# A change to a kernel

A Trainium2 kernel in Tile for eight cores. Each change is traced through the code before it is run; then its result is given, and at the end why.

## The inputs

From the reference program:

~~~python
D_MODEL = 1024
BATCH = 1
SEQ = 2048
DEPTH = 1
GRID_W = 64
CTX_LEN = 256
N_FOURIER_GROUPS = 4
FOURIER_GROUP_DIM = 128
FOURIER_WIDTH = N_FOURIER_GROUPS * FOURIER_GROUP_DIM
NA_HEADS = 8
HEAD_DIM = 64
NA_WIDTH = NA_HEADS * HEAD_DIM
IN_WIDTH = FOURIER_WIDTH + 3 * NA_WIDTH
WIN_ROWS = 8
WIN_COLS = 16
N_BRANCHES = 2
D_FF = 4 * D_MODEL
ROPE_THETA = 10000.0
NORM_EPS = 1e-6
N_MOD = 6
kernel_name = "hybrid_fourier_natten_dit_block"
_drawn_inputs = setup_float32
def setup_float32(seed: int = 0) -> dict:
    key = jax.random.key(0)
    ks = jax.random.split(key, 20)
    nrm = lambda k, shape, s: jax.random.normal(k, shape, jnp.float32) * s
    return {
        "x": nrm(ks[0], (BATCH, SEQ, D_MODEL), 1.0),
        "c": nrm(ks[1], (BATCH, D_MODEL), 1.0),
        "ctx": nrm(ks[2], (BATCH, CTX_LEN, D_MODEL), 1.0),
        "c_ctx": nrm(ks[3], (D_MODEL,), 1.0),
        "w_ada": nrm(ks[4], (DEPTH, D_MODEL, N_MOD * D_MODEL), D_MODEL ** -0.5),
        "b_ada": nrm(ks[5], (DEPTH, N_MOD * D_MODEL), 0.02),
        "norm1_g": 1.0 + nrm(ks[6], (DEPTH, D_MODEL), 0.02),
        "norm2_g": 1.0 + nrm(ks[7], (DEPTH, D_MODEL), 0.02),
        "w_in": nrm(ks[8], (DEPTH, D_MODEL, IN_WIDTH), D_MODEL ** -0.5),
        "q_norm_g": 1.0 + nrm(ks[9], (DEPTH, HEAD_DIM), 0.02),
        "k_norm_g": 1.0 + nrm(ks[10], (DEPTH, HEAD_DIM), 0.02),
        "rpb": nrm(ks[11], (DEPTH, NA_HEADS, 2 * WIN_ROWS - 1, 2 * WIN_COLS - 1), 0.1),
        "w_branch_gate": nrm(ks[12], (DEPTH, D_MODEL, N_BRANCHES * D_MODEL), D_MODEL ** -0.5),
        "w_fourier_out": nrm(ks[13], (DEPTH, FOURIER_WIDTH, D_MODEL), FOURIER_WIDTH ** -0.5),
        "w_attn_out": nrm(ks[14], (DEPTH, NA_WIDTH, D_MODEL), NA_WIDTH ** -0.5),
        "w_out": nrm(ks[15], (DEPTH, D_MODEL, D_MODEL), D_MODEL ** -0.5),
        "w_mlp1": nrm(ks[16], (DEPTH, D_MODEL, D_FF), D_MODEL ** -0.5),
        "w_mlp2": nrm(ks[17], (DEPTH, D_FF, D_MODEL), D_FF ** -0.5),
    }
def setup_float32(seed=0):
    import zlib
    import numpy as np
    out = dict(_drawn_inputs(seed))
    spreads = {}
    factors = {'norm1_g': 8.0, 'norm2_g': 3.38, 'q_norm_g': 8.0, 'k_norm_g': 8.0, 'rpb': 8.0}
    for name, (base, spread) in spreads.items():
        noise = np.random.default_rng([zlib.crc32(name.encode()), seed]).standard_normal(out[name].shape)
        drawn = base * np.exp(spread * noise) if base else spread * noise
        out[name] = __import__('jax').numpy.asarray(drawn.astype(out[name].dtype))
    for name, factor in factors.items():
        out[name] = (out[name] * factor).astype(out[name].dtype)
    return out
def setup_inputs():
    return {k: jnp.asarray(v).astype(jnp.bfloat16) for k, v in setup_float32(0).items()}
~~~

## The kernel

This version passes the check below. Parts that the changes do not touch are left out, as marked.

~~~python
import itertools
import numpy as np
import concourse.bass as bass
from concourse import mybir
BF = mybir.dt.bfloat16
F16 = mybir.dt.float16
F32 = mybir.dt.float32
ALU = mybir.AluOpType
AF = mybir.ActivationFunctionType
KB = 1024
GROUPS = [list(range(8))]
ENGINES = {getattr(mybir.EngineType, e) for e in ("PE", "SP", "Pool", "DVE", "Activation")}
def input_shard_spec():
    eight = ("core_a", "core_b", "hbm")
    return {
        "ctx": (None, eight, None),
        "rpb": (None, eight, None, None),
        "w_ada": (None, eight, None),
        "c": (None, eight),
        "c_ctx": (eight,),
    }
def _tables():
    p = np.arange(128)
    ident = np.eye(128, dtype=np.float16)
# ... lines 25 to 55 left out
def kernel(tc, ins, outs):
# ... lines 57 to 72 left out
    with (
        tc.sbuf_pool(name="sb", bufs=1) as pool,
        tc.psum_pool(name="ps", bufs=1) as pp,
        tc.tile_pool(name="dr", bufs=1, space=bass.MemoryType.DRAM) as dpool,
        tc.manual_schedule(engines=ENGINES),
    ):
        cnt = [0]
        def S(name, shape, dt, off):
            cnt[0] += 1
            return pool.tile(shape, dt, name=f"{name}_{cnt[0]}", offset=int(off * KB))
        def mm(shape, dt=F32):
            return pp.tile(shape, dt, name="mm", tag="mm", bufs=3)
        def big(shape, dt=F32):
            return pp.tile(shape, dt, name="big", tag="big", bufs=2)
        def aux(shape, dt=F32):
            return pp.tile(shape, dt, name="aux", tag="aux", bufs=1)
        def after(inst, other, why):
            tc.add_manual_dep(
                inst.ins, other.ins.name,
                mybir.DependencyInfo(mybir.DependencyClass.Sync, mybir.DependencyReason.DATA), reason=why,
            )
        chain = []
        def load(dst, src, behind=None):
            d = nc.sync.dma_start(out=dst, in_=src)
            if behind is not None:
                after(d, behind, "the exchange goes first")
            elif len(chain) >= 2:
                after(d, chain[-2], "short DMA queue")
            chain.append(d)
            return d
# ... lines 103 to 106 left out
        vtok = S("vtok", [128, 18, 64], F16, 177)
        vcr = S("vcr", [32, 8, 64], F16, 57.75)
        th = S("th", [128, 16, 256], F16, 181.5)
        cst = S("cst", [128, 512], F16, 189.5)
        ident, block, rtab, ones = (cst[:, 128 * i : 128 * i + 128] for i in range(4))
        msk = S("msk", [128, 640], F16, 190.5)
        colmask, inner = msk[:, 0:64], msk[:, 64:640]
# ... lines 114 to 131 left out
        epsb = S("epsb", [128, 2], F32, sm + 1.25)
        nmx = S("nmx", [128, 16], F32, sm + 1.3125)
        rsum = S("rsum", [128, 32], F32, sm + 1.375)
        gn_r = S("gn_r", [64, 128], BF, sm + 1.5)
        gq_r = S("gq_r", [8, 16], BF, sm + 1.75)
# ... lines 137 to 162 left out
        def warm(n):
            for _ in range(n):
                j = warmed[0] % 4
                nc.tensor.matmul(
                    pk[j // 2][:, j % 2], lhsT=zero[:, 0:128], rhs=zero[:], start=warmed[0] < 4, stop=False
                )
                warmed[0] += 1
# ... lines 170 to 172 left out
        with tc.collective(
            replica_groups=GROUPS,
            shared_outs=[
                ad1in[:, 0:8], ad2in[:, 0:8], kT[:], vtok[:, 0:16], vcr[:], qT[:], pall[:], yfr[:], yrecv[:]
            ],
            sems=9,
        ) as cc:
            s_ad1, s_ad2, s_k, s_q, s_v, s_c, s_p, s_f, s_y = cc.sems
            nc.scalar.activation(out=cE[:], in_=cT[:], func=AF.Exp, scale=-1.0)
            nc.vector.tensor_scalar(out=cE[:], in0=cE[:], scalar1=1.0, scalar2=None, op0=ALU.add)
            nc.vector.reciprocal(out=cE[:], in_=cE[:])
            nc.vector.tensor_tensor(out=sT[:], in0=cE[:], in1=cT[:], op=ALU.mult)
            sq = S("sq", [128, 1024], F16, 130)
# ... lines 186 to 188 left out
            def mean(c, src, out_):
                nc.vector.tensor_tensor_reduce(
                    out=out_, in0=src, in1=src, scale=1.0 / 1024, scalar=1e-6, op0=ALU.mult, op1=ALU.add, accum_out=c
                )
            def half(c, src, pn):
                nc.scalar.activation(
                    out=sq[0:pn, 0:512], in_=src[:, 512:1024], func=AF.Square, scale=1.0 / 32,
                    accum_out=st[0:pn, 3 + c : 4 + c],
                )
                mean(st[0:pn, c : c + 1], src[:, 0:512], sqx[0:pn, 0:512])
            def log(c, pn, more):
                nc.scalar.activation(out=st[0:pn, c : c + 1], in_=st[0:pn, c : c + 1], func=AF.Ln, bias=more)
            def root(c, pn):
                nc.scalar.activation(out=st[0:pn, c : c + 1], in_=st[0:pn, c : c + 1], func=AF.Exp, scale=-0.5)
            half(2, ct, 32)
            grep = S("grep", [8, 8, 16], BF, 61)
# ... lines 205 to 217 left out
            nc.vector.tensor_scalar(
                out=dg[:], in0=ident[0:32, 0:32], scalar1=st[0:32, 2:3], scalar2=None, op0=ALU.mult
            )
            log(0, 128, st[:, 3:4])
            root(0, 128)
            pg = aux([128, 72])
            warm(4)
            nc.tensor.matmul(pg[:, 0:64], lhsT=gn_r[:], rhs=ident[0:64, 0:64], start=True, stop=True)
            nc.tensor.matmul(
                pg[:, 64:72], lhsT=grep[:].rearrange("p a b -> p (a b)"), rhs=ident[0:8, 0:8], start=True, stop=True
            )
            nc.scalar.copy(
                ad1in[:, 8].rearrange("p (m c) -> p m c", c=2), pg[:, 16:32].unsqueeze(2).to_broadcast([128, 16, 2])
            )
            log(1, 128, st[:, 4:5])
            nc.scalar.copy(gn[:], pg[:, 0:64])
            root(1, 128)
            def scaled_x(t, cs_):
                nc.vector.tensor_scalar(
                    out=xh[:, t, cs_], in0=xt[:, t, cs_], scalar1=st[:, t : t + 1], scalar2=None, op0=ALU.mult
                )
            wperm, tabs = {}, {}
            for g, off in ((2, 32), (1, 40)):
                wperm[g] = S("wperm", [128, 8, 4, 8, 16], BF, off)
            def permute(g, ks, copy=nc.vector.tensor_copy):
                for k in ks:
                    copy(
                        wperm[g][:, k].rearrange("p j h i -> p h j i"),
                        win[g][:, k].rearrange("p (h j i) -> p h j i", h=8, j=4),
                    )
            scaled_x(0, slice(0, 1024))
            permute(2, (4,))
            scaled_x(1, slice(512, 1024))
            load(win[2][:, 6:8], w_in[:, 6:8, 1024:1536], behind=ad1_ready)
            chain.append(nc.sync.dma_start(out=win[2][:, 0:4], in_=w_in[:, 0:4, 1024:1536]))
# ... lines 253 to 258 left out
            rpd = dpool.tile([15, 128], BF, name="rpd")
# ... lines 260 to 274 left out
            warm(2)
            nc.scalar.activation(out=xh[:, 1, 0:512], in_=xt[:, 1, 0:512], func=AF.Copy, scale=st[:, 1:2])
            px = [mm([128, 4, 256], F16) for _ in range(2)]
            pc = mm([128, 8, 32])
            def flip_in(t, ks):
                for k in ks:
                    nc.tensor.transpose(
                        px[k // 4][:, k % 4, 128 * t : 128 * t + 128], xh[:, t, 128 * k : 128 * k + 128], ident
                    )
            for k in range(8):
# ... lines 285 to 292 left out
            def modulation(b):
                nc.vector.tensor_reduce(
                    out=ad1all[:].rearrange("p (a b k) c -> p a b (k c)", a=2, b=2)[:, :, b],
                    in_=ad1in[:].rearrange("p r (a b f) -> p a b f r", a=2, b=2)[:, :, b],
                    axis=mybir.AxisListType.X, op=ALU.add,
                )
                ks = slice(4 * b, 4 * b + 4)
                nc.vector.scalar_tensor_tensor(
                    out=modA[:].rearrange("p (c m) -> p c m", c=2)[:, :, ks],
                    in0=scl.rearrange("p m c -> p c m")[:, :, ks], scalar=1.0,
                    in1=gn[:, ks].unsqueeze(1).to_broadcast([128, 2, 4]), op0=ALU.add, op1=ALU.mult,
                )
            modulation(1)
            hc = S("hc", [128, 8, 32], F32, 140)
            def context(k0, k1):
                nc.vector.tensor_tensor(
                    out=hc[:, k0:k1], in0=pc[:, k0:k1],
                    in1=modA[:, 8 + k0 : 8 + k1].unsqueeze(2).to_broadcast([128, k1 - k0, 32]), op=ALU.mult
                )
                nc.vector.tensor_tensor(
                    out=hxT[:, k0:k1, 256:288], in0=hc[:, k0:k1],
                    in1=shf[:, k0:k1, 1:2].to_broadcast([128, k1 - k0, 32]), op=ALU.add
                )
            def token(k):
                out_ = hxT[:, k, 0:256]
                if k < 4:
                    nc.vector.tensor_scalar(
                        out=out_, in0=px[0][:, k], scalar1=modA[:, k : k + 1], scalar2=shf[:, k, 0:1],
                        op0=ALU.mult, op1=ALU.add,
                    )
                else:
                    nc.scalar.activation(
                        out=out_, in_=px[1][:, k - 4], func=AF.Identity, scale=modA[:, k : k + 1],
                        bias=shf[:, k, 0:1],
                    )
            for k in range(4, 8):
                token(k)
                if k == 4:
                    nc.scalar.copy(gqk[:, 0:8], pg[:, 64:72])
            permute(2, (7,), nc.scalar.copy)
            context(4, 8)
            modulation(0)
# ... lines 335 to 349 left out
            def tables(w, a):
# ... lines 351 to 353 left out
                for T, jj, src, neg in ((T0, 0, 0, 0), (T0, 1, 1, 1), (T1, 0, 1, 0), (T1, 1, 0, 0)):
                    j = 2 * a + jj
                    if a:
                        angle = rope[:, src, 4:68].unsqueeze(1).to_broadcast([128, 4, 64])
                    else:
                        angle = rope[:, src, 0:4].unsqueeze(2).to_broadcast([128, 4, 64])
                    o = T[:, j].rearrange("p (r c) -> p r c", r=4)
                    gain = gqk[:, 8 * neg + 4 * w + j : 8 * neg + 4 * w + j + 1]
                    if w:
                        nc.scalar.activation(out=o, in_=angle, func=AF.Copy, scale=gain)
                    else:
                        nc.gpsimd.tensor_scalar(out=o, in0=angle, scalar1=gain, scalar2=None, op0=ALU.mult)
            tables(1, 0)
# ... lines 367 to 372 left out
            def project_v(t):
                ps = mm([128, 512])
                for k in range(8):
                    nc.tensor.matmul(
                        ps[:], lhsT=hxT[:, k, 128 * t : 128 * t + 128], rhs=win[3][:, k], start=k == 0, stop=k == 7
                    )
                nc.scalar.copy(vr[:, t], ps[:])
                if t:
                    n = cc.remote_dma_broadcast_einops(
                        vtok[:, 0:16].rearrange("p (t r) d -> p t r d", t=2), vr[:], remote_sem=s_v,
                        rearrange="R p t (S d) -> S p t R d",
                    )
                    cc.wait_inc(s_v, n, acquire=[vtok[:, 0:16]])
            def project_vc():
                ps = mm([128, 128])
                for k in range(8):
                    for j in range(4):
# ... lines 390 to 393 left out
                for j in range(4):
                    nc.scalar.copy(vrc[:, j], ps[32 * j : 32 * j + 32])
                n = cc.remote_dma_broadcast_einops(
                    vcr[:], vrc[:].rearrange("t j f -> t (j f)"), remote_sem=s_c, rearrange="R t (S f) -> S t R f"
# ... lines 398 to 400 left out
                for u in range(4):
                    (nc.sync if u < 2 else nc.gpsimd).dma_start(
                        out=vtok[32 * u : 32 * u + 32, 16:18],
                        in_=vcr[:].rearrange("t (q r) f -> t r q f", r=4)[:, u],
                    )
                load(csb[:].rearrange("p a b c d -> p (a b c d)"), t_cs[bass.ds(pid, 1)][0])
            def project(w, g):
                nt = 288 if w else 256
                raw = S("raw", [128, 4, nt], F16, 128 if w else 130.5)
                sqk = S("sqk", [128, 4, nt], BF, 133 if w else 135.5)
                wp = wperm[g][:].rearrange("p k j h i -> p k j (h i)")
                if w:
# ... lines 413 to 418 left out
                    for h in range(2):
                        rh = raw[:, 2 * h : 2 * h + 2]
                        nc.scalar.copy(rh, pk[h][:, :, 0:nt])
                        nc.vector.tensor_tensor(out=sqk[:, 2 * h : 2 * h + 2], in0=rh, in1=rh, op=ALU.mult)
                    nc.vector.tensor_tensor(out=sqk[:, 0:2], in0=sqk[:, 0:2], in1=sqk[:, 2:4], op=ALU.add)
                    tables(1, 1)
                    return raw, sqk, nt
                for j in range(4):
                    ps = mm([128, nt])
                    for k in range(8):
                        nc.tensor.matmul(ps[:], lhsT=wp[:, k, j], rhs=hxT[:, k, 0:nt], start=k == 0, stop=k == 7)
                    nc.scalar.copy(raw[:, j], ps[:])
                    nc.scalar.activation(out=sqk[:, j], in_=ps[:], func=AF.Square)
                    if j == 1:
                        rotate(1, *kp)
                nc.vector.tensor_tensor(out=sqk[:, 0:2], in0=sqk[:, 0:2], in1=sqk[:, 2:4], op=ALU.add)
                return raw, sqk, nt
            def rotate(w, raw, sqk, nt):
                pss = aux([128, nt])
                for j in range(2):
                    nc.tensor.matmul(pss[:], lhsT=block, rhs=sqk[:, j], start=j == 0, stop=j == 1)
                lnv = S("lnv", [128, nt], F32, 138)
                rst = S("rst", [128, nt], F16, 139.25 if w else 140)
                nc.scalar.activation(out=lnv[:], in_=pss[:], func=AF.Ln, bias=epsb[:, 1:2])
                nc.scalar.activation(out=rst[:], in_=lnv[:], func=AF.Exp, scale=-0.5)
                T0, T1 = tabs[w]
                ro = S("ro", [128, 2, 2, nt], F16, 141 if w else 143.5)
                for hf, T in ((0, T0), (1, T1)):
                    m0 = S("m0", [128, 4, 256], F16, 146 + 2 * hf)
                    nc.vector.tensor_tensor(out=m0[:], in0=raw[:, :, 0:256], in1=T[:], op=ALU.mult)
                    mv = m0[:].rearrange("p (a b) t -> p a b t", b=2)
                    nc.vector.tensor_tensor(out=ro[:, :, hf, 0:256], in0=mv[:, :, 0], in1=mv[:, :, 1], op=ALU.add)
                if w:
                    for j in range(4):
# ... lines 453 to 459 left out
                )
                dst, sem = (kT, s_k) if w else (qT, s_q)
                n = 0
                for u in range(2):
# ... lines 464 to 466 left out
            def four(g):
                ps = mm([128, 256])
                for k in range(8):
                    nc.tensor.matmul(
                        ps[:], lhsT=win[0][:, k, 128 * g : 128 * g + 128], rhs=hxT[:, k, 0:256],
                        start=k == 0, stop=k == 7,
                    )
                nc.scalar.copy(fT[:, g], ps[:])
            def gate(m):
                ps = mm([128, 256])
                for k in range(8):
                    nc.tensor.matmul(
                        ps[:], lhsT=wg[m // 4][:, k, 128 * (m % 4) : 128 * (m % 4) + 128], rhs=hxT[:, k, 0:256],
                        start=k == 0, stop=k == 7,
                    )
                nc.scalar.activation(out=th[:, m], in_=ps[:], func=AF.Tanh, scale=0.5)
            bE = {}
            bI = S("bI", [128, 832], F16, 0)
            def mirrored(i0, n):
                full = tbf[:]
                return bass.AP(full.tensor, full.offset + 64 * i0 + 63, [full.ap[0], [64, n], [-1, 64]])
            def bias_tables():
                for e, (t, i0) in enumerate(((0, 6), (1, 4), (14, 2), (15, 0))):
                    bE[t] = S("bE", [128, 768], F16, 1.75 + 1.5 * e)
                    nc.vector.memset(bE[t][:, 512:768], 0.0)
                    nc.vector.tensor_tensor(
                        out=bE[t][:, 0:512].rearrange("p (a b) -> p a b", a=8), in0=mirrored(i0, 8),
                        in1=colmask.unsqueeze(1).to_broadcast([128, 8, 64]), op=ALU.add,
                    )
                nc.vector.memset(bI[:, 512:768], 0.0)
                for c0, c1, i0 in ((0, 512, 0), (512, 576, 768)):
                    nc.vector.tensor_tensor(
                        out=bI[:, i0 : i0 + c1 - c0].rearrange("p (a b) -> p a b", b=64),
                        in0=mirrored(2 + c0 // 64, (c1 - c0) // 64),
                        in1=inner[:, c0:c1].rearrange("p (a b) -> p a b", b=64), op=ALU.add,
                    )
            kp = project(1, 2)
            qp = project(0, 1)
            project_v(0)
            rotate(0, *qp)
            project_v(1)
            project_vc()
            bias_tables()
            nc.scalar.preload_act_table_set("exp_and_others")
            four(0)
            four(1)
            yout = S("yout", [128, 16, 64], F16, 27)
            live = {}
            prs = [S("pr", [128, 896], F16, 16 + 1.75 * i) for i in range(2)]
            for pr in prs:
                nc.gpsimd.memset(pr[:, 832:896], 0.0)
            def geom(t):
                edge = t in bE
                return edge, 768 if edge else 832, min(max(t - 2, 0), 12)
            def strips(t):
                edge, nk, b0 = geom(t)
                rows = slice(64 * (t % 2), 64 * (t % 2) + 64)
                cuts = [b0, 8, b0 + 4] if b0 < 8 < b0 + 4 else [b0, b0 + 4]
                for u0, u1 in zip(cuts, cuts[1:]):
                    h, r0 = u0 // 8, u0 % 8
                    yield 128 * (u0 - b0), kT[rows, r0 : r0 + u1 - u0, 128 * h : 128 * h + 128]
                if not edge:
                    h, r0 = (b0 + 4) // 8, (b0 + 4) % 8
                    yield 768, kT[rows, r0, 128 * h : 128 * h + 64]
                yield 512, kT[rows, :, 256:288]
            def score(t0):
                pss = [big([128, 1024]) for _ in range(2)]
                for pair in itertools.zip_longest(strips(t0), strips(t0 + 1)):
                    for u, strip in enumerate(pair):
                        if strip is None:
                            continue
                        t, (c0, keys) = t0 + u, strip
                        n = int(np.prod(keys.shape[1:]))
                        nc.tensor.matmul(
                            pss[u][:, c0 : c0 + n],
                            lhsT=qT[64 * u : 64 * u + 64, t % 8, 128 * (t // 8) : 128 * (t // 8) + 128], rhs=keys,
                            start=True, stop=True,
                        )
                for u in range(2):
                    t = t0 + u
                    edge, nk, b0 = geom(t)
                    bias = bE[t] if edge else bI
                    sc = S("sc", [128, 832], F32, 8 + 3.5 * u)
                    nc.vector.tensor_tensor_reduce(
                        out=sc[:, 0:nk], in0=pss[u][:, 0:nk], in1=bias[:, 0:nk], scale=-1.0, scalar=3.0e38, op0=ALU.add,
                        op1=ALU.min, accum_out=nmx[:, t : t + 1],
                    )
                    live[t] = sc
            def weigh(t):
                edge, nk, b0 = geom(t)
                sc = live[t]
                pr = prs[t % 2]
                nc.scalar.activation(
                    out=pr[:, 0:nk], in_=sc[:, 0:nk], func=AF.Exp, scale=-1.0, bias=nmx[:, t : t + 1],
                    accum_out=rsum[:, t : t + 1],
                )
                live[t] = pr
            four(2)
            four(3)
            score(0)
            pq = S("pq", [128, 2, 512], F16, 155)
            for t in range(2):
                ps = mm([128, 4, 128])
                for g in range(4):
                    nc.tensor.matmul(
                        ps[:, g], lhsT=fT[:, g].rearrange("p (m e) -> p e m", e=2)[:, t], rhs=rtab,
                        start=True, stop=True,
                    )
                copy = nc.vector.tensor_copy if t else nc.scalar.copy
                copy(
                    pq[:, t].rearrange("p (c g l) -> p g c l", c=2, g=4), ps[:].rearrange("p g (c l) -> p g c l", c=2)
                )
            n = cc.remote_dma_broadcast_einops(pall[:], pq[:], remote_sem=s_p, repeat="R p a f -> S p R a f")
            cc.wait_inc(s_p, n, acquire=[pall[:]])
            p_sent = cc.last_trigger
            weigh(0)
            weigh(1)
            load(wg[2][:], w_gate[:, :, 1024:1536], behind=p_sent)
            load(wad2[:], w_ada[:, 2048:6144])
            wfr = dpool.tile([4, 64, 1024], BF, name="wfr")
            back_rows = bass.AP(w_fo.tensor, w_fo.offset + 127 * 1024, [[128 * 1024, 4], [-1024, 63], [1, 1024]])
            load(wfr[:, 1:64], back_rows)
            nc.sync.dma_start(out=wfr[:, 0], in_=w_fo.rearrange("(g d) n -> g d n", g=4)[:, 64])
            load(wg[3][:], w_gate[:, :, 1536:2048])
            ao = S("ao", [128, 4, 1024], BF, 136)
            load(ao[:], w_ao)
            fo = S("fo", [128, 4, 1024], BF, 128)
            lo = w_fo.rearrange("(q g d) n -> d g q n", q=2, g=2)
            hi = wfr[:].rearrange("(q g) l n -> l g q n", q=2)
            load(fo[0:64, 0:2], lo[0:64, 0])
            nc.sync.dma_start(out=fo[64:128, 0:2], in_=lo[0:64, 1])
            nc.sync.dma_start(out=fo[0:64, 2:4], in_=hi[:, 0])
            chain.append(nc.sync.dma_start(out=fo[64:128, 2:4], in_=hi[:, 1]))
            wo = S("wo", [128, 8, 1024], BF, 144)
            def flip_p(t):
                edge, nk, b0 = geom(t)
                pr = live[t]
                pt = mm([128, 7, 128], F16)
                nu = 6 if edge else 7
                for u in range(nu):
                    nc.tensor.transpose(pt[:, u], pr[:, 128 * u : 128 * u + 128], ident)
                pT = S("pT", [128, 7, 128], F16, 19.5 + 1.75 * (t % 2))
                nc.vector.tensor_copy(pT[:, 0:nu], pt[:, 0:nu])
                nc.vector.reciprocal(out=rsum[:, 16 + t : 17 + t], in_=rsum[:, t : t + 1])
                live[t] = pT
            def values(t):
                edge, nk, b0 = geom(t)
                pT = live.pop(t)
                units = [b0, b0 + 1, b0 + 2, b0 + 3, 16, 17] + ([] if edge else [b0 + 4])
                if t % 8 == 0:
                    live["y"] = aux([128, 8, 64])
                pys = live["y"]
                for u, vi in enumerate(units):
                    nc.tensor.matmul(
                        pys[:, t % 8], lhsT=pT[:, u], rhs=vtok[:, vi], start=u == 0, stop=u == len(units) - 1
                    )
                if t % 2:
                    nc.vector.tensor_tensor(
                        out=yout[:, t - 1 : t + 1], in0=pys[:, t % 8 - 1 : t % 8 + 1],
                        in1=rsum[:, 15 + t : 17 + t].unsqueeze(2).to_broadcast([128, 2, 64]), op=ALU.mult,
                    )
            gate(0)
            gate(1)
            eo = [S("eo", [128, 4, 72], F16, 29 + 0.75 * e) for e in range(2)]
            nq = S("nq", [128, 2, 72], F16, 30.5)
            ny = S("ny", [128, 16, 2, 8], F16, 31)
            yfx = S("yfx", [128, 16, 4, 2, 8], F16, 34)
            yfT = S("yfT", [128, 4, 256], F16, 32)
            def seq(e):
                ps = mm([128, 5, 72])
                for c in range(4):
                    for r in range(8):
                        nc.tensor.matmul(
                            ps[:, c], lhsT=pall[:, r, e, 128 * c : 128 * c + 128], rhs=csb[:, r, e, c // 2],
                            start=r == 0, stop=r == 7,
                        )
                for r in range(8):
                    nc.tensor.matmul(
                        ps[:, 4], lhsT=pall[:, r, e, 256:512].rearrange("p (l u) -> p l u", u=2)[:, :, 0],
                        rhs=csb[:, r, e, 0], start=r == 0, stop=r == 7,
                    )
                nc.scalar.copy(eo[e][:, 0:2], ps[:, 0:2])
                nc.scalar.activation(out=eo[e][:, 2:4], in_=ps[:, 2:4], func=AF.Copy, scale=keep[:, 0:1])
                nc.scalar.copy(nq[:, e], ps[:, 4])
            def back(ap, dims):
                last = ap.offset + sum(-s * (n - 1) for s, n in dims if s < 0)
                return bass.AP(ap.tensor, last, [ap.ap[0], *[list(d) for d in dims]])
            def spread():
                nc.gpsimd.memset(gcol[:], 0.0)
                tot = [S("tot", [128, 4, 72], F16, 36 + 0.75 * t) for t in range(2)]
                for t, op in enumerate((ALU.add, ALU.subtract)):
                    nc.gpsimd.tensor_tensor(out=tot[t][:], in0=eo[0][:], in1=eo[1][:], op=op)
                    n0, n1 = (nq[:, e].rearrange("p (b j) -> p b j", j=9) for e in range(2))
                    nc.gpsimd.tensor_tensor(out=ny[:, :, t][:, 0:8], in0=n0[:, :, 0:8], in1=n1[:, :, 0:8], op=op)
                    mir = back(ny[:, 8:16, 1 - t], [[-16, 8], [-1, 8]])
                    nc.gpsimd.tensor_tensor(out=mir, in0=n0[:, :, 1:9], in1=n1[:, :, 1:9], op=op)
                for t in range(2):
                    u, v = (tot[t][:, 2 * c : 2 * c + 2].rearrange("p q (b j) -> p q b j", j=9) for c in range(2))
                    for sign, op, inv in ((0, ALU.subtract, ALU.add), (1, ALU.add, ALU.subtract)):
                        cs_ = slice(2 * sign, 2 * sign + 2)
                        nc.gpsimd.tensor_tensor(
                            out=yfx[:, 0:8, cs_, t].rearrange("p b q i -> p q b i"), in0=u[:, :, :, 0:8],
# ... lines 669 to 683 left out
            def gather():
                full = yfr[:]
                for a in range(2):
                    src = bass.AP(
                        full.tensor, full.offset + (64 + 7 * 128 if a else 0),
                        [full.ap[0], [8, 8], [-128 if a else 128, 8], [1, 8]],
                    )
                    out_ = yfT[:].rearrange("p c (t l) -> p (c t) l", t=2)[:, :, 64 * a : 64 * a + 64]
                    nc.gpsimd.tensor_copy(out_.rearrange("p f (r i) -> p f r i", i=8), src)
            uf = S("uf", [128, 8, 256], F16, 40)
            def merge_f(m):
                ps = mm([128, 256])
                for k in range(4):
                    nc.tensor.matmul(
                        ps[:], lhsT=fo[:, k, 128 * m : 128 * m + 128], rhs=yfT[:, k], start=k == 0, stop=k == 3
                    )
                nc.vector.scalar_tensor_tensor(
                    out=uf[:, m], in0=th[:, m], scalar=1.0, in1=ps[:], op0=ALU.add, op1=ALU.mult
                )
            gb = S("gb", [128, 2, 1024], F16, 48)
            gd = dpool.tile([16, 128], F16, name="gd")
            gcol = S("gcol", [128, 128], F16, 44)
            grow = S("grow", [16, 128], F16, 44.25)
            def gains():
                ps = mm([128, 128])
                nc.tensor.matmul(ps[:], lhsT=gcol[:], rhs=ident, start=True, stop=True)
                nc.scalar.copy(grow[:], ps[0:16])
                nc.gpsimd.dma_start(out=gd[:], in_=grow[:])
            mod2 = S("mod2", [128, 8], F32, 61.5)
            def finish_ada():
                nc.vector.tensor_reduce(
                    out=ad2all[:].rearrange("p m k -> p (m k)"), in_=ad2in[:].rearrange("p r f -> p f r"),
                    axis=mybir.AxisListType.X, op=ALU.add,
                )
                nc.vector.scalar_tensor_tensor(
                    out=mod2[:], in0=ad2all[:, 2], scalar=1.0, in1=gn[:, 8:16], op0=ALU.add, op1=ALU.mult
                )
                for w, (col, f) in enumerate(((0, 0.5), (3, 1.0))):
                    nc.gpsimd.tensor_scalar(
                        out=gcol[:, 8 * w : 8 * w + 8], in0=ad2all[:, col], scalar1=f, scalar2=None, op0=ALU.mult
                    )
            def ada2():
                pa = mm([128, 32])
                for m in range(32):
                    nc.tensor.matmul(
                        pa[:, m : m + 1], lhsT=wad2[:, 128 * m : 128 * m + 128], rhs=sT[:, 0:1], start=True, stop=True
                    )
                nc.vector.tensor_copy(ad2[:], pa[:])
                nc.vector.tensor_copy(ad2in[:, 8], gn[:, 32:64])
                n = cc.remote_dma_broadcast_einops(ad2in[:, 0:8], ad2[:], remote_sem=s_ad2, repeat="R p f -> S p R f")
                cc.wait_inc(s_ad2, n, acquire=[ad2in[:, 0:8]])
            fill = {t: [] for t in range(16)}
            for m, t in enumerate((0, 1, 2, 3, 4, 6, 7, 8, 9, 10, 11, 12, 13, 14)):
                fill[t].append(lambda m=m: gate(m + 2))
            fill[4].append(lambda: seq(0))
            fill[5].append(lambda: seq(1))
            fill[6].append(spread)
            fill[8].append(ada2)
            fill[14].append(finish_ada)
            fill[10].append(gather)
            fill[14] += [lambda: merge_f(0)]
            fill[15] += [lambda: merge_f(1), gains]
            for t in range(0, 16, 2):
                flip_p(t)
                if t < 14:
                    score(t + 2)
                for f in fill[t]:
                    f()
                flip_p(t + 1)
                if t < 14:
                    weigh(t + 2)
                    weigh(t + 3)
                for f in fill[t + 1]:
                    f()
                values(t)
                values(t + 1)
            n = cc.remote_dma_broadcast_einops(
                yrecv[:], yout[:], remote_sem=s_y, rearrange="R p (a S) f -> S p a R f"
            )
            cc.wait_inc(s_y, n, acquire=[yrecv[:]])
            y_sent = cc.last_trigger
            load(wo[:, :, 512:1024], w_out[:, :, 512:1024], behind=y_sent)
            load(
                gb[:].rearrange("p w f -> p (w f)"), bass.AP(gd[:].tensor, gd[:].offset, [[0, 128], [1, 2048]])
            )
            w1, w2 = [], {}
            for g in range(8):
                w1.append(S("w1", [128, 8, 512], BF, (64, 72, 96, 112, 120, 80, 104, 88)[g]))
                load(w1[g][:], w_1[:, :, 512 * g : 512 * g + 512])
            nc.scalar.preload_act_table_set("natural_log_exp_and_others")
            yaT = S("yaT", [128, 4, 256], F16, 38)
            def flip_ya(t):
                pt = big([128, 4, 128], F16)
                for g in range(4):
                    nc.tensor.transpose(
                        pt[:, g], yrecv[:, t, 2 * g : 2 * g + 2].rearrange("p a b -> p (a b)"), ident
                    )
                (nc.scalar.copy if t else nc.vector.tensor_copy)(yaT[:, :, 128 * t : 128 * t + 128], pt[:])
            for m in range(2, 6):
                merge_f(m)
            flip_ya(0)
            flip_ya(1)
            merge_f(6)
            merge_f(7)
        mg = S("mg", [128, 8, 256], F16, 168.5)
        for m in range(8):
            ps = mm([128, 256])
            for k in range(4):
                nc.tensor.matmul(
                    ps[:], lhsT=ao[:, k, 128 * m : 128 * m + 128], rhs=yaT[:, k], start=k == 0, stop=k == 3
                )
            ua = S("ua", [128, 256], F16, 36 + 0.5 * (m % 2))
            nc.vector.scalar_tensor_tensor(
                out=ua[:], in0=th[:, 8 + m], scalar=1.0, in1=ps[:], op0=ALU.add, op1=ALU.mult
            )
            (nc.gpsimd if m in (1, 3, 5) else nc.vector).tensor_tensor(
                out=mg[:, m], in0=uf[:, m], in1=ua[:], op=ALU.add
            )
        x2 = S("x2", [128, 2, 1024], F16, 172.5)
        h2T = S("h2T", [128, 8, 256], F16, 164)
        aT = [S("aT", [128, 8, 256], BF, 128 + 4 * q) for q in range(4)]
        for g in range(8):
            h, q = g // 4, g % 4
            w2[g] = S("w2", [128, 8, 512], BF, (0, 8, 16, 24, 32, 40, 144, 152)[g])
            load(w2[g][:], w_2[:, 8 * q : 8 * q + 8, 512 * h : 512 * h + 512])
        def hidden(m, t0, t1):
            nt = t1 - t0
            ps = mm([128, nt])
            for k in range(8):
                nc.tensor.matmul(
                    ps[:], lhsT=w1[m // 4][:, k, 128 * (m % 4) : 128 * (m % 4) + 128], rhs=h2T[:, k, t0:t1],
                    start=k == 0, stop=k == 7,
                )
            rl = S("rl", [128, 256], BF, 186.5 + 0.5 * (m % 2))
            nc.scalar.activation(out=rl[:, 0:nt], in_=ps[:], func=AF.Relu)
            nc.vector.tensor_tensor(out=aT[m // 8][:, m % 8, t0:t1], in0=rl[:, 0:nt], in1=rl[:, 0:nt], op=ALU.mult)
        def wout(t, c0, c1, slot, first=None, square=True):
            ps = big([128, c1 - c0])
# ... lines 822 to 828 left out
            nc.vector.tensor_tensor(out=of[:], in0=ps[:], in1=gb[:, 0, c0:c1], op=ALU.mult)
            nc.vector.tensor_tensor(out=x2[:, t, c0:c1], in0=of[:], in1=xt[:, t, c0:c1], op=ALU.add)
            if square:
                squares(t, c0, c1, slot)
        def squares(t, c0, c1, slot):
            nc.scalar.activation(
                out=S("sq2", [128, c1 - c0], F16, 176.5 + 2 * t + c0 / 512)[:], in_=x2[:, t, c0:c1], func=AF.Square,
                scale=1.0 / 32, accum_out=st[:, 3 + slot : 4 + slot],
            )
        def partial(t):
            c = 3 + 3 * t
            nc.vector.scalar_tensor_tensor(
                out=st[:, c : c + 1], in0=st[:, c : c + 1], scalar=1e-6, in1=st[:, c + 1 : c + 2], op0=ALU.add,
                op1=ALU.add,
            )
        def norm(t):
            c = 3 + 3 * t
            r_ = st[:, 10 + t : 11 + t]
            nc.scalar.activation(out=r_, in_=st[:, c + 2 : c + 3], func=AF.Ln, bias=st[:, c : c + 1])
            nc.scalar.activation(out=r_, in_=r_, func=AF.Exp, scale=-0.5)
        xh2 = [S("xh2", [128, 1024], F16, 182.5 + 2 * t) for t in range(2)]
        def scaled(t):
            nc.vector.tensor_scalar(
                out=xh2[t][:], in0=x2[:, t], scalar1=st[:, 10 + t : 11 + t], scalar2=None, op0=ALU.mult
            )
        def flip_x(t):
            pt = [mm([128, 4, 128], F16) for _ in range(2)]
            for k in range(8):
                nc.tensor.transpose(pt[k // 4][:, k % 4], xh2[t][:, 128 * k : 128 * k + 128], ident)
            return pt
        def shift(t, pt, ks):
            for k in ks:
                out_ = h2T[:, k, 128 * t : 128 * t + 128]
                if k < 4:
                    nc.vector.tensor_scalar(
                        out=out_, in0=pt[0][:, k], scalar1=mod2[:, k : k + 1], scalar2=ad2all[:, 1, k : k + 1],
                        op0=ALU.mult, op1=ALU.add,
                    )
                else:
                    nc.scalar.activation(
                        out=out_, in_=pt[1][:, k - 4], func=AF.Identity, scale=mod2[:, k : k + 1],
                        bias=ad2all[:, 1, k : k + 1],
                    )
        def hidden_first(between):
# ... lines 873 to 902 left out
        def second():
            pb = flip_x(1)
            shift(1, pb, (4, 0, 5, 1, 6, 2, 7, 3))
# ... lines 906 to 913 left out
        with tc.collective(replica_groups=GROUPS, shared_outs=[o[:] for o in orecv], sems=10) as cc:
            stores = {}
            whole, low, high = slice(0, 128), slice(0, 64), slice(64, 128)
            order = {1: ((0, whole),), 2: ((1, whole),), 3: ((2, whole),), 4: ((3, whole),), 5: ((4, whole), (5, whole))}
            order[7] = ((6, slice(0, 40)),)
            order[8] = ((6, slice(40, 128)), (8, low), (8, high))
            wl = S("wl", [128, 32, 128], BF, 112)
            for q, (h, c0, c1, t) in enumerate(pieces):
                final = q == len(pieces) - 1
                cs_ = slice(512 * h + c0, 512 * h + c1)
                ps = big([128, c1 - c0])
                for k in range(32):
                    rhs = wl[:, k] if final else w2[4 * h + k // 8][:, k % 8, c0:c1]
                    nc.tensor.matmul(
                        ps[:], lhsT=aT[k // 8][:, k % 8, 128 * t : 128 * t + 128], rhs=rhs, start=k == 0,
                        stop=k == 31,
                    )
                    if final and k == 23:
                        nc.tensor.matmul(ps[:], lhsT=ident, rhs=x2[:, t, cs_], start=False, stop=False)
                ob = S("ob", [128, c1 - c0], BF, 104 + q)
                if final:
                    last = nc.vector.tensor_copy(ob[:], ps[:])
                else:
                    of = S("of", [128, c1 - c0], F32, 56 + 2 * (q % 2))
                    nc.vector.tensor_tensor(out=of[:], in0=ps[:], in1=gb[:, 1, cs_], op=ALU.mult)
                    last = nc.vector.tensor_tensor(out=ob[:], in0=of[:], in1=x2[:, t, cs_], op=ALU.add)
                if q in (2, 3, 4, 5):
                    j = q - 2
# ... lines 942 to 944 left out
                    )
                for sem, rows in ((q, low), (q + 1, high)) if final else ((q, whole),):
                    got = orecv[min(q, 7)][rows, :, c0 % 256 : c0 % 256 + c1 - c0]
                    n = cc.remote_dma_broadcast_einops(
                        got, ob[rows], remote_sem=cc.sems[sem], repeat="R p f -> S p R f"
                    )
                    cc.wait_inc(cc.sems[sem], n, acquire=[got])
                stores[q] = (t, slice(512 * h + c0 // 256 * 256, 512 * h + c0 // 256 * 256 + 256))
                for u, rows in order.get(q, ()):
                    d = nc.sync.dma_start(
                        out=out[rows, :, stores[u][0], stores[u][1]], in_=orecv[min(u, 7)][rows]
                    )
                    after(d, last, "behind the exchange of a later piece")
~~~

## The check

Each version is built for the chip and then run in the instruction-level simulator with its race detector on. The run must end, and the outputs must be finite and agree with the reference within bounds. A version can fail by a data race, a semaphore race, a deadlock, NaN or inf, wrong values, a read of memory that it has not written, or a refusal by the build. The simulator fills memory that was never written with NaN and refuses most reads of bytes that still belong to an earlier tile. Tile gives a tile its slot at its first write; tiles of one tag take their slots in the order in which the code first writes them, while other ready work may be reordered; a deadlock over slots is found when the kernel is built.

## Change 1, to the kernel above

~~~diff
--- before.py
+++ after.py
@@ -604,7 +604,8 @@
                 pt = mm([128, 7, 128], F16)
                 nu = 6 if edge else 7
                 for u in range(nu):
-                    nc.tensor.transpose(pt[:, u], pr[:, 128 * u : 128 * u + 128], ident)
+                    for h in (slice(0, 64), slice(64, 128)):
+                        nc.tensor.transpose(pt[:, u, h], pr[h, 128 * u : 128 * u + 128], ident[h, h])
                 pT = S("pT", [128, 7, 128], F16, 19.5 + 1.75 * (t % 2))
                 nc.vector.tensor_copy(pT[:, 0:nu], pt[:, 0:nu])
                 nc.vector.reciprocal(out=rsum[:, 16 + t : 17 + t], in_=rsum[:, t : t + 1])
~~~

### Trace

1. The diff has one hunk, in `flip_p`. Each full transpose of `pr[:, 128u:128u+128]` (128 partitions by 128 columns, F16) into `pt[:, u]` becomes two transposes. Half h reads `pr[h, 128u:128u+128]`, 64 partitions by 128 columns, uses `ident[h, h]`, 64 by 64, and writes `pt[:, u, h]`, 128 partitions by 64 columns. Tag `mm` (3 slots), `pr`, `ident` and `pT` are touched; no semaphore is named.

2. Shapes. With `out = in.T @ identity`, in is [64, 128], so the output is [128, 64], contracted over 64 partitions. `pt[:, u, h]` is [128, 64] F16. For h = 64..128 the operands are `pr[64:128]` and `ident[64:128, 64:128]`, both starting at partition 64. `ident` is a slice of `cst`, columns 0 to 127, so `ident[64:128, 64:128]` is the diagonal block, an identity if the table is `np.eye(128)`, as `ident = np.eye(128, dtype=np.float16)` prints. Values: `pt[c, u, q] = pr[q, 128u+c]` for q in both halves, the same as before.

3. Are the operands legal? Contraction on 64 rows at partition 0 or 64 gives row tiles at 0 and 64; the TensorE page of the Trainium skill has the row position come from the operand's start partition, at 0/32/64/96. The existing code already uses row-64 operands: `lhsT=qT[64 * u : 64 * u + 64, ...]` in `score`. Dtype is F16 in and out, as before. Each output run is 64 two-byte elements, even, starting at byte 256u or 256u+128, both 4-byte aligned, so the paired-word write of a 2-byte transpose lands each element in place.

4. Bank layout. `pt` is [128, 7, 128] F16 = 7·256 = 1792 bytes per partition, within one 2 KiB bank. Each `pt` is therefore one bank, and both halves of every u write that same bank, all four quadrants, since 128 output partitions are written.

5. Does the order of the two halves matter? The first half occupies rows 0..63 and the second rows 64..127: different row tiles, the same bank and same quadrants. The PSUM page states that different row tiles are not able to access the same PSUM bank at the same time, that software must keep them apart, and that two TensorE writes from different row tiles of one tiling mode into one bank × quadrant raise the collision error. Tensor engine packing lets matmuls of distinct row groups run concurrently, about 4 ns apart.

6. Does anything order them? The trip t = 0 (edge, nu = 6) issues u=0 low, u=0 high, u=1 low, and so on to 12 transposes; t = 2 (inner) issues 14. No instruction of another engine stands between, and they write disjoint columns, so no data dependency links low and high. They are on one engine, so queue order is all there is. In-order start and completion does not prevent overlap of their streams: row tile 0 streams while row tile 64 starts. Tile gives two TensorE instructions queue order only, with row tiles as its stated exception.

7. Does `score` show the contrary? There the pairs alternate u = 0 and u = 1, but into `pss[0]` and `pss[1]`, two separate `big` tiles. Each is [128, 1024] F32 = 4096 bytes, two banks, so different row tiles write different banks. That separation is what `flip_p` now lacks. `project_v` and the others use full 128-row operands, which give a single row tile. `values` contracts on 128 rows too.

8. Other places. Tag `mm` still has one allocation per `flip_p`, so slot order is unchanged. The reader `nc.vector.tensor_copy(pT[:, 0:nu], pt[:, 0:nu])` covers columns of both halves, and its dependency tracks all writes. Columns of `pr` up to 895 are read for inner t; 832 to 895 were zeroed by `nc.gpsimd.memset(pr[:, 832:896], 0.0)`, all partitions, so both halves read written bytes. A transpose clears the bank's bits but leaves its data, and nothing accumulates here, so the low half survives the high half.

9. Could the pair be serialized by transpose mode? The Trainium skill does not say that transposes from different row tiles are kept apart; it describes a transpose as a MATMUL with a mode bit, so the row-tile rule applies to it.

10. Weighing: values, shapes and space hold. What stands is the unordered pair of row tiles 0 and 64 writing the same bank and quadrants, first met at t = 0, u = 0, and repeated on every `flip_p`. The expected result is a PSUM bank conflict reported by the race detector.

Verdict before the run: it fails with a data race (chance of passing: 12 in 100).

### Result

The version failed with a data race.

~~~text
concourse.bass_interp.WorkerRaceCondition: Worker process crashed during simulation: 1 (exit code 1), 7 (exit code 1), 8 (exit code 1)
Worker 1 raised bass_rust.PsumBankConflict: PSUM bank conflict (core 0): PE WRITE(mm_679) and the earlier PE WRITE(mm_679) both use PSUM bank 5, partitions 0-31, and nothing orders them: the earlier instruction is PE instruction #472 and engine PE is only synchronized with PE instructions through #438. PSUM collision: two Tensor Engine matmuls from different row tiles (stationary operands at SBUF partitions 0 and 64, tiling mode 64x128) write the same PSUM bank quadrant (partitions 0-127 and 0-127) without ordering. The PE array runs different row tiles of one tiling mode concurrently; on trn2 [cut]
Prior Instruction I-680 :  PE Matmult wait:S[DVE_88]>=75 out=[dt.float16@mm_679_set:[[896, 128], [1, 64]]] in=[dt.float16@cst_8_111_set:[[512, 64], [1, 64]], dt.float16@pr_84_582_set:[[896, 64], [1, 128]]] start_tensor_calc=True stop_tensor_calc=True is_transpose=True tile_size=(64, 128) tile_position=(0, 0) ldweights=False  layer=timed_kernel
Current Instruction I-681 :  PE Matmult out=[dt.float16@mm_679_set+64:[[896, 128], [1, 64]]] in=[dt.float16@cst_8_111_set+32832:[[512, 64], [1, 64]], dt.float16@pr_84_582_set+57344:[[896, 64], [1, 128]]] start_tensor_calc=True stop_tensor_calc=True is_transpose=True tile_size=(64, 128) tile_position=(64, 0) ldweights=False  layer=timed_kernel
Prior Instruction Traceback:
File "kernel.py", line 748, in kernel
flip_p(t)
File "kernel.py", line 608, in flip_p
nc.tensor.transpose(pt[:, u, h], pr[h, 128 * u : 128 * u + 128], ident[h, h])
~~~

## Trying a fix

Steps 5 and 6 found this fault: I-680 (row tile 0) and I-681 (row tile 64), the two halves at u = 0, both write mm_679 in bank 5, and PE is synchronized only through #438, before #472. Each row tile needs its own bank, as in `score`.

~~~diff
--- before.py
+++ after.py
@@ -602,11 +602,13 @@
                 edge, nk, b0 = geom(t)
                 pr = live[t]
-                pt = mm([128, 7, 128], F16)
+                pt = [mm([128, 7, 64], F16) for _ in range(2)]
                 nu = 6 if edge else 7
+                halves = (slice(0, 64), slice(64, 128))
                 for u in range(nu):
-                    for h in (slice(0, 64), slice(64, 128)):
-                        nc.tensor.transpose(pt[:, u, h], pr[h, 128 * u : 128 * u + 128], ident[h, h])
+                    for e, h in enumerate(halves):
+                        nc.tensor.transpose(pt[e][:, u], pr[h, 128 * u : 128 * u + 128], ident[h, h])
                 pT = S("pT", [128, 7, 128], F16, 19.5 + 1.75 * (t % 2))
-                nc.vector.tensor_copy(pT[:, 0:nu], pt[:, 0:nu])
+                for e, h in enumerate(halves):
+                    nc.vector.tensor_copy(pT[:, 0:nu, h], pt[e][:, 0:nu])
                 nc.vector.reciprocal(out=rsum[:, 16 + t : 17 + t], in_=rsum[:, t : t + 1])
                 live[t] = pT
~~~

The two row tiles write separate `mm` slots, hence separate banks. When a slot changes row tile, PE first waits for the copy that read its former tile. Each tile takes 896 bytes, and two of the three slots are live at once, with no new bank. Both copies together fill every column of `pT` that `values` reads. The added slot demand could deadlock, but every earlier `mm` tile has its readers earlier in the code, so this risk is small. Chance of passing: 90 in 100.

The patched version passed the check.

The pass confirms that a separate `mm` tile for each half removes the conflict, and that three slots suffice without a deadlock; the patched version was not run on a chip. It cures the fault, adds no order beyond what the slots bring, and keeps the split of every transpose. It takes a second slot of tag `mm` in each `flip_p` and reads PSUM by two copies instead of one. No other printed place needs the same repair.

## Why change 1 failed

The PSUM page of the Trainium skill gives the rule: different row tiles may not access one PSUM bank at the same time, and software must keep them apart. Before the change each transpose in `flip_p` spanned all 128 rows, a single row tile, so queue order was enough.

A chip is likely exposed: the page measured error 1004 or silently wrong sums for matmuls in this arrangement. That a pair of transposes behaves the same is inferred here.

The trace in hindsight. The forecast was right. Steps 4 to 6 decided it, and step 7 found the telling contrast, `score` giving each row tile its own `pss`.

Recounted: 12 transposes for an edge t and 14 for an inner one hold; 1792 and 4096 bytes hold; byte starts 256u and 256u+128 hold. In the patched version each tile takes 7·64·2 = 896 bytes.

One statement is false. Step 7: "`project_v` and the others use full 128-row operands". The printed matmul with `lhsT=gn_r[:]` contracts over 64 rows and the one with `grep` over 8, both into `pg`. This does not touch the finding.

The result settles the doubt of step 9: the checker applies the row-tile rule to transposes, `is_transpose=True`. Step 2 made its values depend on the table being an identity, which comes from a partly left-out function; the pass of the patched version bears it out.

To carry over. When a matmul or transpose is split over its contraction rows, check that operands of one tiling mode starting at different partitions, such as 0 and 64, write different PSUM tiles, or that a wait or an explicit drain orders their writes; disjoint columns and TensorE queue order do not separate row tiles of one tiling mode in one bank and quadrant.
